# A change to a kernel

A Trainium2 kernel in raw Bass. Each change is traced through the code before it is run; then its result is given, and at the end why.

## The inputs

From the reference program:

~~~python
D_MODEL = 1024
BATCH = 1
SEQ = 2048
DEPTH = 1
EXPAND = 2
D_MIX = EXPAND * D_MODEL
D_CONV = D_MIX // 2
D_GMLP = D_MIX - D_CONV
CONV_GROUPS = 8
CONV_GROUP_DIM = D_CONV // CONV_GROUPS
GMLP_HEADS = 8
GMLP_HEAD_DIM = D_GMLP // GMLP_HEADS
CONV_WIDTH = 31
CONV_HALF = CONV_WIDTH // 2
CHUNK = 128
EPS = 1e-6
D_IN = 3 * D_CONV + 3 * D_GMLP
SPLITS = (D_CONV, 2 * D_CONV, 3 * D_CONV, 3 * D_CONV + D_GMLP, 3 * D_CONV + 2 * D_GMLP)
_first_inputs = first_inputs
_narrow_inputs = first_inputs
D_MIX_2 = D_MODEL
HYENA_WIDTH = D_MIX_2 // 2
POOL_WIDTH = D_MIX_2 - HYENA_WIDTH
HYENA_ORDER = 2
N_DIRECTIONS = 2
SHORT_CONV = 3
FILTER_EMB = 33
FILTER_BANDS = (FILTER_EMB - 1) // 2
FILTER_HIDDEN = 64
FAST_DECAY_PCT = 0.3
SLOW_DECAY_PCT = 1.5
DECAY_TARGET = 1e-2
POOL_WINDOWS = (2, 4, 8, 16)
POOL_GROUP = POOL_WIDTH // len(POOL_WINDOWS)
HYENA_IN = (HYENA_ORDER + 1) * HYENA_WIDTH
PROJ_WIDTH = HYENA_IN + HYENA_WIDTH + 2 * POOL_WIDTH
GRID_W = 64
ATT_HEADS = 8
def setup_inputs(seed=0):
    out = dict(first_inputs(seed))
    for name, value in second_inputs(seed + 1).items():
        if name != "x":
            out[name + "_2"] = value
    for name, value in third_inputs(seed + 2).items():
        if name != "x":
            out[name + "_3"] = value
    return out
def setup_inputs(seed=0):
    import zlib
    import numpy as np
    out = dict(_drawn_inputs(seed))
    spreads = {}
    factors = {'b_out_3': 8.0}
    for name, (base, spread) in spreads.items():
        noise = np.random.default_rng([zlib.crc32(name.encode()), seed]).standard_normal(out[name].shape)
        drawn = base * np.exp(spread * noise) if base else spread * noise
        out[name] = __import__('jax').numpy.asarray(drawn.astype(out[name].dtype))
    for name, factor in factors.items():
        out[name] = (out[name] * factor).astype(out[name].dtype)
    return out
~~~

## The kernel

This version passes the check below. Parts that the changes do not touch are left out, as marked.

~~~python
import math
from contextlib import ExitStack
import numpy as np
import concourse.bass as bass
from concourse import mybir
F32 = mybir.dt.float32
F32R = mybir.dt.float32r
ACT = mybir.ActivationFunctionType
ALU = mybir.AluOpType
AXX = mybir.AxisListType.X
S_LEN = 2048
D = 1024
# ... lines 13 to 20 left out
    def up(self, ev):
        self.n[0] += self.step
        if self.c.counting:
            assert ev not in self.at, ev
            self.at[ev] = self.n[0]
        assert self.at[ev] == self.n[0], ev
        return self.sem, self.step
# ... lines 28 to 34 left out
    def wait_ge(self, sem, value):
        return self
    def then_inc(self, sem, value):
        return self
# ... lines 39 to 45 left out
        self.c, self.banks = c, banks
        self.restart()
        self.bank, self.before = {}, {}
# ... lines 49 to 53 left out
        self.before[key] = self.held.get(b)
# ... lines 55 to 59 left out
def make_context(nc, ctx, A):
    c = K()
    c.nc, c.A, c.counting = nc, A, True
# ... lines 63 to 70 left out
    def dsig(name, on=None):
        return sig(name, on, 16)
    c.sig, c.dsig = sig, dsig
# ... lines 74 to 78 left out
    c.banks = Banks(c, c.P)
# ... lines 80 to 85 left out
    def view(name, off, *dims, r=False):
        n = 1
        for d in dims:
            n *= d
        assert off + n <= c.NF, (name, off, dims)
        v = nc.alloc_sbuf_tensor_at(name, [128, n], F32R if r else F32, offset=base + 4 * off, align_bytes=4)[:, :]
        if len(dims) == 2:
            return v.rearrange("p (a b) -> p a b", b=dims[1])
        if len(dims) == 3:
            return v.rearrange("p (a b c) -> p a b c", b=dims[1], c=dims[2])
        return v
    c.view = view
    c.ident = view("ident", take(128), 128)
    c.ones = view("ones", take(128), 128)
# ... lines 100 to 103 left out
    c.R0 = 1330
    c.R1 = c.R0 + 16384
    c.R2 = c.R0 + 32768
    c.HH = [view(f"hh{tb}", c.R0 + 8192 * tb, 8, 512, r=True) for tb in range(4)]
# ... lines 108 to 110 left out
    c.Y = nc.dram_tensor("y_tiles", (16, 128, S_LEN), F32, kind="Internal").ap()
    c.GD = nc.dram_tensor("g_tiles", (24, 128, S_LEN), F32, kind="Internal").ap()
    c.const_ld, c.const_ms = dsig("const_ld"), sig("const_ms")
    c.by_act, c.by_dve = sig("bank_read_by_act"), sig("bank_read_by_dve")
    c.w_raw = [dsig(f"w_raw{i}") for i in range(2)]
    c.w_hi, c.w_lo = sig("w_hi"), sig("w_lo")
    c.proj = sig("proj_done")
    c.ht_hi, c.ht_lo_dve, c.ht_lo_pool = sig("ht_hi"), sig("ht_lo_dve"), sig("ht_lo_pool")
    c.rows_tr = sig("rows_turned")
# ... lines 120 to 123 left out
    return c.by_act[key] if key in c.by_act.at else c.by_dve[key]
def take_bank(e, c, key, banks=None):
    banks = banks or c.banks
    p = banks.take(key)
    before = banks.before[key]
    if before is not None:
        e.wait_ge(*emptied(c, before))
    return p
def row(A, name):
    a = A[name]
    return a[0, :] if len(a.shape) == 2 else a
class Stream:
# ... lines 136 to 138 left out
        self.H = c.view(f"wsplit_{blk}", off + 2048, ring, 2048, r=True)
# ... lines 140 to 156 left out
    def high(self, e, n):
        c = self.c
        e.wait_ge(*c.w_raw[n % 2][self.blk, n])
        e.activation(self.H[:, n % self.ring, 0:1024], self.raw[:, n % 2, :], ACT.Copy).then_inc(*c.w_hi.up((self.blk, n)))
    def low(self, e, n):
        c = self.c
        e.wait_ge(*c.w_hi[self.blk, n])
        e.tensor_tensor(self.H[:, n % self.ring, 1024:2048], self.raw[:, n % 2, :], self.H[:, n % self.ring, 0:1024],
                        ALU.subtract).then_inc(*c.w_lo.up((self.blk, n)))
# ... lines 166 to 173 left out
    def rows(self, e, out, n, i):
        c, s = self.c, n % self.ring
        tb, j = i // 4, (i % 4) * 128
# ... lines 177 to 184 left out
def out_half(e, c, p, KT, yh, yl, WO, h, before=None):
# ... lines 186 to 193 left out
def rsqrt(e, c, out, in_, scale, chain, ev):
    e.activation(out, in_, ACT.Ln, scale=scale, bias=c.eps[:in_.shape[0], :]).then_inc(*chain.up((ev, 0)))
    e.wait_ge(*chain[ev, 0])
    return e.activation(out, out, ACT.Exp, scale=-0.5).then_inc(*chain.up((ev, 1)))
def transform_constants():
# ... lines 199 to 217 left out
    wa = np.zeros((128, 2, 128))
# ... lines 219 to 228 left out
    for b in range(32):
        for q in range(2):
            j = 2 * b + q
            re, im = slice(64 * q, 64 * q + 32), slice(64 * q + 32, 64 * q + 64)
            if j:
                th = TWO_PI * ((n2 * (j + 128 * k2)) % 4096) / 4096
                cs, sn = np.cos(th), np.sin(th)
# ... lines 236 to 246 left out
            for v in range(1, 32):
                f = 128 * v if v < 16 else 64 + 128 * (v - 16)
                row, cc = (re, 0) if v < 16 else (im, 1)
# ... lines 250 to 260 left out
    L = S_LEN
# ... lines 262 to 268 left out
    tb = np.stack([2048 - n - 32 * i for n in range(32)])
# ... lines 270 to 324 left out
def b1_layout(c):
    L = c.b1 = K()
    R0, R2, view, take = c.R0, c.R2, c.view, c.take
# ... lines 328 to 342 stand in the diff
    o = R2 + 10240
    L.AP = [view("conv_in0", o, 2080), view("conv_in1", o + 2080, 2080)]
    L.CV = view("conv_acc", o + 4160, 2048)
    L.sgt = view("b1_sig", o + 6208, 2, 512)
    L.ost = view("b1_ost", o + 7232, 2, 512)
    L.bst = view("v_stats", take(384), 16, 24)
    L.mv, L.rs = view("v_mv", take(32), 16, 2), view("v_rs", take(16), 16)
    L.s2 = view("x1_ss", take(32), 2, 16)
    L.WO = view("wo1", R0, 16, 2048, r=True)
    L.woraw = view("wo1_raw", R2 + 12288, 4, 1024)
    L.LD = view("o1_ld", R2, 4, 1024)
    L.BT, L.wsT = view("sg_bias", R2 + 4096, 8, 128), view("w_s_t", R2 + 5120, 8, 128)
    L.fg, L.gate = view("final_g", R2 + 6144, 1024), view("gate_b", R2 + 7168, 1024)
    p = [R2 + 8192, R2 + 12288]
    L.yh = [view(f"o1_yh{q}", p[q], 2, 1024, r=True) for q in range(2)]
    L.yl = [view(f"o1_yl{q}", p[q] + 2048, 2, 1024, r=True) for q in range(2)]
    L.sq = [view(f"o1_sq{q}", p[q] + 1024, 1024) for q in range(2)]
    L.red = [view(f"o1_red{q}", p[q] + 3072, 256) for q in range(2)]
    L.mu = [view(f"o1_mu{q}", p[q] + 3328, 128) for q in range(2)]
    L.rsd = [view(f"o1_rsd{q}", p[q] + 3456, 128) for q in range(2)]
    L.X, L.CB = view("o1_x", R2 + 16384, 1024), [L.LD[:, 0, :], view("o1_conv", R2 + 17408, 1024)]
    L.T = [view(f"o1_t{q}", p[q], 1024) for q in range(2)]
    L.sq0 = view("o1_sq_first", p[0] + 2048, 1024)
    L.GR = c.nc.dram_tensor("gate_row", (1024,), F32, kind="Internal").ap()
    L.VR = c.nc.dram_tensor("v_rows", (S_LEN, D), F32, kind="Internal").ap()
    L.slots, n = [], 0
    for ch in range(8):
        L.slots += [("w", n), ("w", n + 1)]
        for tb in range(4):
# ... lines 372 to 376 left out
        for tb in range(4):
# ... lines 378 to 383 left out
    L.conv, jobs = {}, []
    for at, s in enumerate(L.slots):
        many = {"glu": 4, "a": 4, "gate": 4, "bg": 2, "u": 2, "v": 6, "conv": 62}.get(s[0], 0)
        L.conv[at], jobs = jobs[:many], jobs[many:]
        if s[0] == "conv":
            jobs = [(s[1], h, j) for h in range(2) for j in range(31)]
    L.conv_rest = jobs
    L.ostr, L.sgr, L.sg_user = {}, {}, {}
# ... lines 392 to 399 left out
    L.ost_at = {n: s for s, n in L.ostr.items()}
    sig, dsig = c.sig, c.dsig
    L.par_zero, L.par_ld, L.par_tr = sig("par_zero"), dsig("par_ld"), sig("par_turned")
    L.x_ld = [dsig(f"x_ld{q}") for q in range(4)]
    L.ost_out = [dsig(f"b1_out{q}", L.x_ld[q]) for q in range(2)]
    L.wa_ld = [dsig(f"w_ada_ld{q}") for q in range(2)]
    L.brow_ld = dsig("gate_bias_ld")
    L.stat, L.scaled = sig("b1_row_stats"), sig("b1_rows_scaled")
    L.ada, L.ms_done = sig("ada_done"), sig("ada_shift_scale")
    L.gate_st = dsig("gate_row_st")
# ... lines 410 to 415 stand in the diff
    c.wo_ld, c.wo_hi, c.wo_lo_dve, c.wo_lo_pool = L.wo_ld, L.wo_hi, L.wo_lo_dve, L.wo_lo_pool
    L.mv_done, L.o_ld, L.c_ld = sig("v_mean_var"), [dsig(f"o1_ld{q}") for q in range(4)], dsig("o1_const_ld")
    L.o_act, L.o_dve, L.o_pool, L.o_pe = sig("o1_act"), sig("o1_dve"), sig("o1_pool"), sig("o1_pe")
    L.cv_ld = [L.o_ld[0], dsig("o1_conv_ld", L.brow_ld)]
    L.xin, L.x1_st = dsig("o1_x_ld"), dsig("x1_st")
def b1_sp(e, c):
    L, A = c.b1, c.A
# ... lines 423 to 437 stand in the diff
                e.wait_ge(*L.conv_step[ch, h, 30])
                e.dma_start(c.Y[ch][:, h * 1024:(h + 1) * 1024], L.CV[:, h * 1024:(h + 1) * 1024]) \
                    .then_inc(*L.cv_out[h].up(ch))
    for at, s in enumerate(L.slots):
# ... lines 442 to 447 stand in the diff
                e.wait_ge(*L.conv_step[7, 1, 30])
                e.wait_ge(*L.cv_out[0][7])
                e.wait_ge(*L.cv_out[1][7])
            for k in range(i - 2, i + 2):
                b1_wo_load(e, c, k)
# ... lines 453 to 458 stand in the diff
                b1_conv_load(e, c, 0)
                b1_gate_load(e, c, 0)
                b1_v_load(e, c, 0)
                b1_u_load(e, c, 0)
# ... lines 463 to 468 stand in the diff
        e.wait_ge(*(L.wo_lo_pool if k % 2 else L.wo_lo_dve)[1, k - 4])
    e.dma_start(L.woraw[:, k % 4, :], c.A["w_out"][0][k * 128:(k + 1) * 128, :]).then_inc(*L.wo_ld[k % 4].up((1, k)))
def by_channels(dram, i):
    return dram[:, :, i * 128:(i + 1) * 128].rearrange("k p t -> p k t")
def b1_conv_load(e, c, i):
    L = c.b1
    e.dma_start(L.CB[i % 2].rearrange("p (k t) -> p k t", k=8), by_channels(c.Y[0:8], i)).then_inc(*L.cv_ld[i % 2].up(("conv", i)))
def b1_gate_load(e, c, i):
    L = c.b1
    e.dma_start(L.LD[:, 1, :].rearrange("p (k t) -> p k t", k=8), by_channels(c.GD[0:8], i)).then_inc(*L.o_ld[1].up(i))
def b1_v_load(e, c, i):
    L = c.b1
    e.dma_start(L.LD[:, 2, :], L.VR[i * 128:(i + 1) * 128, :]).then_inc(*L.o_ld[2].up(i))
def b1_u_load(e, c, i):
    L = c.b1
    e.dma_start(L.LD[:, 3, :].rearrange("p (k t) -> p k t", k=8), by_channels(c.Y[8:16], i)).then_inc(*L.o_ld[3].up(i))
def b1_out_sp(e, c):
    L = c.b1
# ... lines 487 to 505 left out
def b1_projected(c):
    L = c.b1
    return [c.proj[1, 46, ("v", 14)], c.w_lo[1, 47], c.by_act["v", 46, 3, 14], L.bn[3, 14, 1], L.cv_out[0][7], L.cv_out[1][7],
            L.ost_out[0].end(), L.ost_out[1].end(), L.wo_lo_dve[1, 10], L.wo_lo_pool[1, 11]]
def b1_act(e, c):
    L, A, col = c.b1, c.A, c.col
    e.wait_ge(*c.const_ms["eps"])
    e.wait_ge(*L.par_zero[0])
    for tile, table in enumerate((PROWS1, PROWS2)):
        at = 0
        for name, n in table:
            e.dma_start(L.praw[at:at + n, tile, :], flat_rows(A[name])).then_inc(*L.par_ld.up(name))
            at += n
# ... lines 519 to 553 stand in the diff
                if n == 3:
                    e.wait_ge(*c.by_dve["par"])
                L.W.free(e, n, lambda m: (m, 3) if m < 40 else (m - m % 2, ("v", 14)))
                L.W.high(e, n)
        elif s[0] in ("glu", "bg"):
            kind, n, ch, tb = s
            r = L.sgr[s]
            e.wait_ge(*c.proj[1, n, tb])
# ... lines 562 to 568 stand in the diff
            if s[0] == "gate":
                kind, n, ch, tb = s
# ... lines 571 to 574 left out
                e.dma_start(c.GD[ch][:, tb * 512:(tb + 1) * 512], L.ost[:, r % 2, :]).then_inc(*L.ost_out[r % 2].up((1, r)))
            else:
# ... lines 577 to 579 left out
                e.activation(L.ost[:, r % 2, :], c.banks[s][:, :], ACT.Copy).then_inc(*c.by_act.up(s))
# ... lines 581 to 589 left out
        elif s[0] == "u":
# ... lines 591 to 593 left out
            e.dma_start(c.Y[8 + ch][:, tb * 512:(tb + 1) * 512], L.ost[:, r % 2, :]).then_inc(*L.ost_out[r % 2].up((1, r)))
    b1_out_act(e, c)
def b1_ost_free(e, c, r):
    L = c.b1
    if r >= 2:
        e.wait_ge(*L.ost_out[r % 2][1, r - 2])
        before = L.ost_at[r - 2]
# ... lines 601 to 603 left out
    L = c.b1
    e.wait_ge(*L.wo_ld[k % 4][1, k])
    e.activation(L.WO[:, k, 0:1024], L.woraw[:, k % 4, :], ACT.Copy).then_inc(*L.wo_hi.up((1, k)))
def b1_first_act(e, c, i):
    L, A = c.b1, c.A
# ... lines 609 to 625 left out
    L, q = c.b1, i % 2
# ... lines 627 to 636 left out
    L, q = c.b1, i % 2
# ... lines 638 to 647 left out
def b1_out_act(e, c):
    L, A = c.b1, c.A
    for s in b1_projected(c):
        e.wait_ge(*s)
    def high(i):
        q = i % 2
        e.wait_ge(*L.o_pool["u", i])
        e.activation(L.yh[q][:, 1, :], L.LD[:, 3, :], ACT.Copy).then_inc(*L.o_act.up(("h1", i)))
        e.wait_ge(*L.o_dve["w", i])
        if i >= 2:
            e.wait_ge(*L.o_act["x1sq", i - 2])
        e.activation(L.yh[q][:, 0, :], L.CB[q], ACT.Copy).then_inc(*L.o_act.up(("h0", i)))
    def result(i):
        s, T = L.s2[:, 0, i:i + 1], L.T[i % 2]
        e.wait_ge(*L.o_pool["x", i])
        e.activation(T, L.X, ACT.Square, accum_out=s).then_inc(*L.o_act.up(("xsq", i)))
# ... lines 664 to 667 left out
        e.activation(T, L.X, ACT.Square, accum_out=L.s2[:, 1, i:i + 1]).then_inc(*L.o_act.up(("x1sq", i)))
# ... lines 669 to 672 left out
    e.wait_ge(*L.gate_st[0])
    e.dma_start(L.gate, L.GR.partition_broadcast(128)).then_inc(*L.c_ld.up("gate"))
    e.wait_ge(*L.mv_done[15])
    rsqrt(e, c, L.rs[:, 1:16], L.mv[:, 1:16, 1:2].rearrange("p a b -> p (a b)"), 1.0, L.o_act, "rs")
    for i in range(16):
# ... lines 678 to 681 left out
        if i < 15:
            b1_norm_act(e, c, i + 1)
            high(i + 1)
    result(15)
    e.wait_ge(*L.o_act["x1sq", 15])
    rsqrt(e, c, c.rstd2, L.s2[:, 1, :], 1.0 / D, L.o_act, "rstd2")
def b1_dve(e, c):
    L, col = c.b1, c.col
    e.memset(c.ones, 1.0).then_inc(*c.const_ms.up("ones"))
    e.memset(c.eps, EPS).then_inc(*c.const_ms.up("eps"))
    e.memset(c.zb[:, :], 0.0).then_inc(*c.const_ms.up("zb"))
# ... lines 693 to 724 stand in the diff
    e.wait_ge(*L.pads[3])
    def conv(steps):
        for ch, h, j in steps:
            a, v = L.AP[ch % 2], L.CV[:, h * 1024:(h + 1) * 1024]
            if j == 0:
                e.wait_ge(*c.by_dve["a", 5 * ch + 1, ch, 3])
                if ch:
                    e.wait_ge(*L.cv_out[h][ch - 1])
                e.tensor_scalar(v, a[:, h * 1024:(h + 1) * 1024], c.convw(0, ch), cb[:, ch:ch + 1], ALU.mult, ALU.add) \
                    .then_inc(*L.conv_step.up((ch, h, 0)))
            else:
                e.wait_ge(*L.conv_step[ch, h, j - 1])
                e.scalar_tensor_tensor(v, a[:, h * 1024 + j:(h + 1) * 1024 + j], c.convw(j, ch), v, ALU.mult, ALU.add) \
                    .then_inc(*L.conv_step.up((ch, h, j)))
    for at, s in enumerate(L.slots):
        if s[0] == "a":
# ... lines 741 to 744 left out
            if ch >= 2:
                e.wait_ge(*L.conv_step[ch - 2, 1, 30])
# ... lines 747 to 753 left out
            b1_ost_free(e, c, q)
            e.tensor_tensor(L.ost[:, q % 2, :], c.banks[s][:, :], L.sgt[:, r % 2, :], ALU.mult).then_inc(*c.by_dve.up(s))
# ... lines 756 to 761 stand in the diff
            if g == 3 and i % 4 == 0 and i:
                for k in (i - 4, i - 2):
# ... lines 764 to 769 left out
def b1_wo_low(e, c, k, done):
    L = c.b1
    e.wait_ge(*L.wo_hi[1, k])
    e.tensor_tensor(L.WO[:, k, 1024:2048], L.woraw[:, k % 4, :], L.WO[:, k, 0:1024], ALU.subtract).then_inc(*done.up((1, k)))
def b1_first_dve(e, c, i):
    L = c.b1
# ... lines 776 to 794 left out
    L, q = c.b1, i % 2
# ... lines 796 to 813 left out
    L, q = c.b1, i % 2
# ... lines 815 to 839 left out
def b1_out_dve(e, c):
    L = c.b1
    for s in b1_projected(c):
        e.wait_ge(*s)
    def low(i):
        q = i % 2
        e.wait_ge(*L.o_act["h0", i])
        e.tensor_tensor(L.yl[q][:, 0, :], L.CB[q], L.yh[q][:, 0, :], ALU.subtract).then_inc(*L.o_dve.up(("l0", i)))
    def gated(i):
        e.wait_ge(*L.o_pe["out", i, 1])
        if i == 0:
            e.wait_ge(*L.c_ld["gate"])
# ... lines 852 to 862 left out
    for i in range(16):
# ... lines 864 to 869 left out
        if i < 15:
            b1_norm_dve(e, c, i + 1)
            low(i + 1)
    gated(15)
# ... lines 874 to 892 stand in the diff
        if s[0] == "v" and s[2] == 3 and s[3] == 10:
# ... lines 894 to 896 left out
    def low(i):
        q, ug = i % 2, L.LD[:, 3, :]
        e.wait_ge(*L.o_act["h1", i])
        e.tensor_tensor(L.yl[q][:, 1, :], ug, L.yh[q][:, 1, :], ALU.subtract).then_inc(*L.o_pool.up(("l1", i)))
    low(0)
# ... lines 902 to 910 left out
def b1_units(e, c, i):
    L = c.b1
# ... lines 913 to 916 left out
def b1_pe(e, c):
    L = c.b1
    e.wait_ge(*c.const_ld["pair"])
    e.wait_ge(*c.const_ms["zb"])
    p = take_bank(e, c, "par")
# ... lines 922 to 954 stand in the diff
            p = take_bank(e, c, s)
            e.wait_ge(*c.w_lo[1, n])
# ... lines 957 to 959 left out
            L.W.cols(e, p, n, tb).then_inc(*c.proj.up((1, n, tb)))
        elif s[0] == "v":
            kind, n, g, i = s
            p = take_bank(e, c, s)
# ... lines 964 to 969 stand in the diff
        e.wait_ge(*s)
    for i in range(16):
# ... lines 972 to 981 left out
        for h in range(2):
            p = take_bank(e, c, ("out", 1, i, h))
            t = out_half(e, c, p, 16, lambda k: L.yh[q][:, k // 8, (k % 8) * 128:(k % 8) * 128 + 128],
                         lambda k: L.yl[q][:, k // 8, (k % 8) * 128:(k % 8) * 128 + 128], L.WO, h, before if h == 0 else None)
# ... lines 986 to 991 stand in the diff
        e.wait_ge(*L.c_ld["ws"])
        wsr = L.X.rearrange("p (a b) -> p a b", b=128)
        for g in range(2):
            p = take_bank(e, c, ("wsT", g))
# ... lines 996 to 998 left out
    elif i == 6:
        for g in range(2):
            p = take_bank(e, c, ("sum", g))
            e.wait_ge(*c.by_act["wsT", g])
            e.matmul(p[:, :], c.ones, L.wsT[:, 4 * g:4 * g + 4, :], start=True, stop=True).then_inc(*L.o_pe.up(("sum", g)))
    elif i == 8:
        b1_means(e, c, 0)
def b1_means(e, c, i):
    L = c.b1
    p = take_bank(e, c, ("st", i))
    e.wait_ge(*L.o_dve["red", i, 1])
    e.matmul(p[:, 0:256], c.ones, L.red[i % 2], start=True, stop=True).then_inc(*L.o_pe.up(("st", i)))
# ... lines 1011 to 1017 left out
def ht_load(e, c, blk, X, tok, rows, tiles):
    for i in tiles:
        if i >= 8:
            e.wait_ge(*c.rows_tr[blk, 8 * (i // 4 - 2) + 7])
        e.wait_ge(*tok(i))
        e.dma_start(rows[:, i % 8, :], X[i * 128:(i + 1) * 128, :]).then_inc(*c.row_ld[i % 8].up((blk, i)))
def ht_pe(e, c, blk, rows, ready):
    for tb in range(4):
# ... lines 1026 to 1032 left out
def b2_layout(c):
    L = c.b2 = K()
    R0, R2, view, sig, dsig = c.R0, c.R2, c.view, c.sig, c.dsig
# ... lines 1036 to 1038 left out
    L.W = Stream(c, 2, R2, 3, [(w_in, q * 128) for q in cols], lambda n: 1)
    o = R2 + 8192
    L.rows = view("b2_rows", o, 8, 1024)
    L.B = [view(f"b2_b{i}", o + 2064 * i, 2064) for i in range(4)]
    L.ost = view("b2_ost", o + 8256, 4, 512)
    L.ec = view("edge_counts", o + 10304, 4, 16)
    at_pw = c.take(512)
    L.pw = view("pool_w", at_pw, 4, 128)
    L.WF, L.Z, L.H = view("mlp_w", o + 8256, 3, 128), view("mlp_z", o + 8640, 512), view("mlp_h", o + 9152, 512)
    L.V, L.Q, L.fc = view("mlp_v", o + 9664, 512), view("mlp_q", at_pw, 512), view("mlp_fc", o + 10304, 8)
    L.GG = c.nc.dram_tensor("filter_hidden", (128, S_LEN), F32, kind="Internal").ap()
    L.slots = []
# ... lines 1051 to 1076 left out
    L.ostr = {}
# ... lines 1078 to 1080 left out
    B = c.b1
    L.pw_ld, L.ec_ld = dsig("pool_w_ld", B.wa_ld[0]), dsig("edge_ld", B.wa_ld[1])
    L.scaled = sig("b2_rows_scaled", B.scaled)
    L.pads, L.pool_step, L.taps = sig("b2_pads", B.pads), sig("pool_step"), sig("taps")
    L.mixed, L.turned = sig("pool_mixed", B.par_tr), sig("time_turned")
    L.st_out = dsig("time_out", B.cv_out[0])
    L.zero, L.m_ld, L.z_ld0, L.g_st = sig("mlp_zero"), dsig("mlp_ld"), dsig("mlp_z_ld", B.wa_ld[0]), dsig("hidden_st", B.par_ld)
    L.mlp_pe, L.mlp_dve, L.mlp_act = sig("mlp_pe"), sig("mlp_dve"), sig("mlp_act")
    L.TT, L.ST = L.B[2][:, 0:2048], L.B[3][:, 0:2048]
    o = R0 + 49929
    at_w = [R0, R0 + 2048, R0 + 4096, R0 + 30720, R0 + 32768, R0 + 34816, R0 + 10240, R0 + 12288]
    L.WO, L.woraw = [view(f"wo2_{k}", a, 2048, r=True) for k, a in enumerate(at_w)], [view(f"wo2_raw{k}", a, 2048) for k, a in enumerate(at_w)]
    L.ZT, L.YP = [view("y2_z0", R0 + 14336, 2, 2048), view("y2_z1", R0 + 22528, 2, 2048)], [view("y2_p0", R0 + 36864, 2, 2048), view("y2_p1", R0 + 6144, 2, 2048)]
    L.UT = [view("y2_u0", R0 + 18432, 2, 2048), view("y2_u1", R0 + 43008, 2, 2048)]
    L.yh, L.yl = [view(f"o2_yh{q}", R0 + 26624 + 2048 * q, 1024, r=True) for q in range(2)], [view(f"o2_yl{q}", R0 + 27648 + 2048 * q, 1024, r=True) for q in range(2)]
    L.yg, L.T, L.junk = view("o2_gated", R0 + 40960, 512), view("o2_t", R0 + 41472, 1024), view("o2_junk", R0 + 42496, 512)
    L.sq, L.pg = view("o2_sq", R0 + 47104, 1024), view("post_g", R0 + 48128, 1024)
    L.X = view("o2_x", R0 + 49152, 2, 1024)
    L.sm = view("o2_sum", c.base, 2, 128)
    L.st = view("o2_st", c.take(16), 2, 8)
    L.hb, L.tb, L.sb = Banks(c, [(c.P[0], c.P[1]), (c.P[2], c.P[3]), (c.P[4], c.P[5])]), Banks(c, [c.P[6]]), Banks(c, [c.P[7]])
    L.o_act, L.o_dve, L.o_pool, L.o_pe = sig("o2_act"), sig("o2_dve"), sig("o2_pool"), sig("o2_pe")
def o2_signals(c):
    L, B, H = c.b2, c.b1, c.hy
# ... lines 1105 to 1117 left out
def mlp_loads(c):
    L, A = c.b2, c.A
# ... lines 1120 to 1127 left out
def b2_sp(e, c):
    L, A = c.b2, c.A
# ... lines 1130 to 1377 left out
JOBS = [(0, 0), (0, 1), (1, 0), (1, 1), (0, 2), (0, 3), (1, 2), (1, 3)]
def hy_layout(c):
# ... lines 1380 to 1395 left out
    L.SH = [c.nc.dram_tensor(f"sh{i}", (32, 128, 128), F32, kind="Internal").ap() for i in range(3)]
    L.gen_ld, L.ld, L.wx_ld, L.wi_ld = dsig("hy_gen_ld", c.b2.m_ld), dsig("hy_const_ld", c.b1.par_ld), dsig("hy_big_ld"), dsig("hy_wi_ld", c.b1.c_ld)
    L.dr_ld, L.dec_ld, L.dr_add = dsig("hy_d_ld"), [dsig(f"hy_dec_ld{r}") for r in range(2)] + [dsig("hy_dec_ld2", c.b1.cv_out[1]), dsig("hy_dec_ld3", c.b1.wa_ld[1])], sig("hy_d_added")
    B = c.b1
# ... lines 1400 to 1422 left out
def hy_sp(e, c):
    L, A = c.hy, c.A
# ... lines 1425 to 1432 left out
    def dec_load(i, groups):
        cs = slice(JOBS[i][1] * 128, (JOBS[i][1] + 1) * 128)
# ... lines 1435 to 1446 left out
    def d_load(i):
        if i:
            e.wait_ge(*L.pe["binv", i - 1, 7])
# ... lines 1450 to 1461 left out
    for i in range(8):
# ... lines 1463 to 1465 left out
        e.dma_start(L.GT[:, :], c.GD[8 + 4 * (od + 1) + ch]).then_inc(*L.g_ld.up(i))
        if i < 6:
            dec_load(i + 2, range(4))
        if 1 <= i < 7 and JOBS[i + 1][0] == 0:
            u_load(i + 1)
# ... lines 1471 to 1477 stand in the diff
        rows = L.SH[2].rearrange("b q n -> (b q) n").rearrange("(p m) n -> p m n", m=32)
        for g in range(4):
            e.dma_start(L.T2[:, 8 * g:8 * g + 8, :], rows[:, 8 * g:8 * g + 8, :]).then_inc(*L.b_ld[g].up(i))
# ... lines 1481 to 1486 stand in the diff
        e.dma_start(dst, src).then_inc(*L.ld.up(n))
# ... lines 1488 to 1505 left out
    def phase(name, i):
        od, ch = JOBS[i]
        cs = slice(ch * 128, (ch + 1) * 128)
        if name == "kgen":
            ak_free(i, "kgen")
            for g in range(8):
                e.wait_ge(*L.pe["wk", i, g])
                e.activation(flat(L.AK[:, 4 * g:4 * g + 4, :]), c.banks["wk", i, g][:, :], ACT.Copy).then_inc(*c.by_act.up(("wk", i, g)))
            rows = L.SH[0].rearrange("b q n -> (b q) n").rearrange("(p m) n -> p m n", m=32)
# ... lines 1515 to 1522 left out
        elif name == "da":
# ... lines 1524 to 1530 left out
            rows = L.SH[1].rearrange("b q n -> (b q) n").rearrange("(p m) n -> p m n", m=32)
# ... lines 1532 to 1539 left out
        elif name == "kspec":
            for g in range(1, 8, 2):
# ... lines 1542 to 1545 left out
                for h in range(2):
                    hs = slice(64 * h, 64 * h + 64)
# ... lines 1548 to 1565 left out
def hy_dve(e, c):
    L = c.hy
    def phase(name, i):
# ... lines 1569 to 1590 left out
        elif name == "kspec":
            for g in range(0, 8, 2):
# ... lines 1593 to 1596 left out
                for h in range(2):
                    hs = slice(64 * h, 64 * h + 64)
# ... lines 1599 to 1635 left out
def hy_pe(e, c):
# ... lines 1637 to 1639 left out
    def phase(name, i):
        od, ch = JOBS[i]
        cs = slice(ch * 128, (ch + 1) * 128)
# ... lines 1643 to 1673 left out
        elif name == "db":
            for g in range(8):
# ... lines 1676 to 1682 left out
                t.then_inc(*L.pe.up(("db", i, g)))
        elif name == "binv":
            for g in range(8):
# ... lines 1686 to 1692 left out
                t.then_inc(*L.pe.up(("binv", i, g)))
        elif name == "ainv":
            for g in range(4):
                e.wait_ge(*L.b_ld[g][i])
            for jg in range(4):
                p = take_bank(e, c, ("ai", i, jg))
                for e_ in range(2):
                    n2 = 16 * e_ + 4 * jg
# ... lines 1701 to 1730 stand in the diff
        e.wait_ge(*c.wo_hi[2, k])
        e.scalar_tensor_tensor(L.WO[k][:, 1024:2048], L.woraw[k][:, 1024:2048], o2_gain(c, k), L.WO[k][:, 0:1024], ALU.mult, ALU.subtract) \
            .then_inc(*c.wo_lo_dve.up((2, k)))
def o2_gain(c, k):
    return c.col(("norm_h_g_2", "norm_p_g_2")[k // 4])[:, k % 4:k % 4 + 1]
def tile_rows(X, i):
# ... lines 1737 to 1745 stand in the diff
        if i >= 2:
            e.wait_ge(*L.x2_st[i % 2][i - 2])
        e.dma_start(L.X[:, i % 2, :], tile_rows(c.X1, i)).then_inc(*L.x_ld[i % 2].up(i))
    for i in range(2):
        x_ld(i)
    for i in range(16):
        e.wait_ge(*L.o_pool[i])
        e.dma_start(tile_rows(c.X2, i), L.X[:, i % 2, :]).then_inc(*L.x2_st[i % 2].up(i))
        if i + 2 < 16:
            x_ld(i + 2)
def o2_act(e, c):
    L = c.b2
    for k in range(8):
        e.wait_ge(*L.wo_ld[k][k])
        e.activation(L.WO[k][:, 0:1024], L.woraw[k][:, 1024:2048], ACT.Copy, scale=o2_gain(c, k)).then_inc(*c.wo_hi.up((2, k)))
    def prep(i):
        b = i % 2
        if i < 1:
            for r in range(2):
                e.wait_ge(*L.yp_ld[r][1])
# ... lines 1766 to 1770 left out
        for r in range(2):
            y = L.YP[r].rearrange("p k (n j) -> p j k n", j=16)[:, i, :, :]
            hs = slice(512 + 256 * r, 768 + 256 * r)
            e.activation(L.yh[b][:, hs].rearrange("p (k n) -> p k n", k=2), y, ACT.Copy).then_inc(*L.o_act.up(("hi", i, 1 + r)))
            e.activation(L.sq[:, hs].rearrange("p (k n) -> p k n", k=2), y, ACT.Square).then_inc(*L.o_act.up(("sq", i, 1 + r)))
        e.wait_ge(*c.by_dve["turn2", i])
        e.activation(L.yh[b][:, 0:512], L.yg, ACT.Copy).then_inc(*L.o_act.up(("hi", i, 0)))
# ... lines 1778 to 1806 left out
def o2_dve(e, c):
    L = c.b2
    def gate(i):
# ... lines 1810 to 1813 left out
        for r in range(2):
            e.wait_ge(*L.z_ld[r][1])
            z = L.ZT[r].rearrange("p q (n j) -> p j q n", j=16)[:, i, :, :]
            hs = slice(256 * r, 256 * r + 256)
# ... lines 1818 to 1821 left out
    def low(i):
        b = i % 2
        for r in range(2):
            y = L.YP[r].rearrange("p k (n j) -> p j k n", j=16)[:, i, :, :]
            hs = slice(512 + 256 * r, 768 + 256 * r)
            e.wait_ge(*L.o_act["hi", i, 1 + r])
            e.tensor_tensor(L.yl[b][:, hs].rearrange("p (k n) -> p k n", k=2), y, L.yh[b][:, hs].rearrange("p (k n) -> p k n", k=2), ALU.subtract) \
                .then_inc(*L.o_dve.up(("lo", i, 1 + r)))
        e.wait_ge(*L.o_act["hi", i, 0])
        e.wait_ge(*c.by_dve["turn2", i])
        e.tensor_tensor(L.yl[b][:, 0:512], L.yg, L.yh[b][:, 0:512], ALU.subtract).then_inc(*L.o_dve.up(("lo", i, 0)))
        e.wait_ge(*L.o_act["sq", i, 0])
        if i:
            e.wait_ge(*L.o_pe["sum", i - 1])
        e.tensor_reduce(L.sm[:, :, :], L.sq.rearrange("p (g k n) -> p g n k", g=2, k=4), AXX, ALU.add).then_inc(*L.o_dve.up(("sum", i)))
    def both(i, h):
        st, hs = L.st[:, i % 2, :], slice(512 * h, 512 * h + 512)
# ... lines 1839 to 1882 left out
def o2_pe(e, c):
    L = c.b2
    def turn(i):
        p = take_bank(e, c, ("turn2", i), L.tb)
        for q in range(4):
            t = e.transpose(p[:, q * 128:(q + 1) * 128], L.UT[q // 2][:, q % 2, i * 128:(i + 1) * 128], c.ident)
        t.then_inc(*L.o_pe.up(("turn", i)))
# ... lines 1890 to 1924 left out
def b3_layout(c):
    L = c.b3 = K()
    view, sig, dsig, R0 = c.view, c.sig, c.dsig, c.R0
# ... lines 1928 to 1967 left out
    def dram(name, *shape):
        return c.nc.dram_tensor(name, shape, F32, kind="Internal").ap()
# ... lines 1970 to 1977 left out
    H, B1, B2 = c.hy, c.b1, c.b2
# ... lines 1979 to 2186 left out
def levels(L, n):
    tb, hd, d, h_ = L.units[n]
    s, out = n % 2, []
    for B, X in ((128, L.X[0]), (64, L.X[1]), (32, L.X[2])):
        h = B // 2
        qs, ks = (slice(h, B), slice(0, h)) if d == 0 else (slice(0, h), slice(h, B))
# ... lines 2193 to 2209 left out
def b3_sp(e, c):
    L, A = c.b3, c.A
# ... lines 2212 to 2262 left out
    def visit_values(v, g):
        pr, groups, g0, g1 = L.visits[v]
        s, cs = v % 2, slice(pr * 128, (pr + 1) * 128)
# ... lines 2266 to 2418 left out
def b3_act(e, c):
# ... lines 2420 to 2446 left out
    def element(n):
        tb, hd, d, h = L.units[n]
        s, qs = n % 2, n % 4
# ... lines 2450 to 2557 left out
def b3_dve(e, c):
# ... lines 2559 to 2625 left out
    def element(n):
        tb, hd, d, h = L.units[n]
        s, qs = n % 2, n % 4
# ... lines 2629 to 3117 left out
def kernel(**inputs):
# ... lines 3119 to 3126 left out
    for name, a in arrays.items():
        A[name[3:]] = nc.dram_tensor(name, a.shape, mybir.dt.from_np(a.dtype), kind="ExternalInput").ap()
# ... lines 3129 to 3132 left out
~~~

## The check

Each version is built for the chip and then run in the instruction-level simulator with its race detector on. The run must end, and the outputs must be finite and agree with the reference within bounds. A version can fail by a data race, a semaphore race, a deadlock, NaN or inf, wrong values, a read of memory that it has not written, or a refusal by the build. The simulator fills memory that was never written with NaN and refuses most reads of bytes that still belong to an earlier tile.

## Change 1, to the kernel above

~~~diff
--- before.py
+++ after.py
@@ -328,15 +328,16 @@
     param_cols(c)
     L.ss, L.rstd = view("b1_ss", take(16), 16), view("b1_rstd", take(16), 16)
     L.ms, L.cs = view("b1_ms", take(16), 16), view("b1_cs", take(8), 8)
-    L.rows = [view(f"b1_x{i}", R0 + 3 * 8192 + i * 1024, 1024) for i in range(8)] + \
-             [view(f"b1_x{8 + i}", R2 + 10240 + i * 1024, 1024) for i in range(8)]
-    L.wa = view("w_ada", R0, 6, 8, 512)
+    L.rows = [view(f"b1_x{i}", R0 + 16384 + i * 1024, 1024) for i in range(16)]
+    L.wa = view("w_ada", R0, 4, 8, 512)
+    L.xt = [view(f"x_t{tb}", o, 8, 512) for tb, o in enumerate((R2 + 10240, R2 + 14336, R0 + 16384, R0 + 24576))]
+    L.wg = [view(f"w_gate{q}", R2 + 1024 * q, 8, 128) for q in range(2)]
     w_in = c.A["w_in"][0]
     tiles = [(w_in, col * 128) for ch in range(8) for col in (8 + ch, ch, 16 + ch, 40 + ch, 24 + ch)] + \
             [(w_in, 4096 + g * 128) for g in range(8)]
     L.W = Stream(c, 1, R2, 4, tiles, lambda n: 2 if n > 40 and n % 2 else 1)
     L.srow = view("ada_row", R2 + 2048, 2048)
-    L.grow, L.brow = view("gate_row_sb", R2 + 4096, 1024), view("gate_bias", R2 + 5120, 1024)
+    L.grow, L.brow = view("gate_row_sb", R2 + 10240, 1024), view("gate_bias", R2 + 11264, 1024)
     L.tmp = view("ht_tmp", R2 + 6144, 4, 512)
     L.junk = view("b1_junk", R2 + 6144, 1024)
     L.praw = view("par_raw", R2 + 8192, 4, 128)
@@ -410,6 +411,8 @@
     L.pads = sig("conv_pads")
     L.conv_step = sig("conv_step")
     L.cv_out = [dsig(f"conv_out{h}") for h in range(2)]
+    L.x_in = [dsig(f"x_in{q}", s) for q, s in enumerate(L.cv_out + L.x_ld[2:4])]
+    L.ws_ld = [dsig(f"w_scale_ld{q}", s) for q, s in enumerate(L.wa_ld + [L.brow_ld, L.gate_st])]
     L.bn = sig("v_stats_done")
     L.wo_ld = [dsig(f"wo_ld{r}") for r in range(4)]
     L.wo_hi, L.wo_lo_dve, L.wo_lo_pool = sig("wo_hi"), sig("wo_lo_dve"), sig("wo_lo_pool")
@@ -423,15 +426,12 @@
     e.dma_start(c.ident, A["k_ident"]).then_inc(*c.const_ld.up("ident"))
     e.dma_start(c.pair[:, :, :], A["k_pair"]).then_inc(*c.const_ld.up("pair"))
     w_ada = A["w_ada"][0]
-    for n in range(6):
-        e.dma_start(L.wa[:, n, :, :], w_ada[:, n * 512:(n + 1) * 512].rearrange("(k p) n -> p k n", p=128)) \
-            .then_inc(*L.wa_ld[n // 4].up(n))
+    for i in range(8):
+        e.dma_start(L.rows[i], A["x"][0][i * 128:(i + 1) * 128, :]).then_inc(*L.x_in[i // 4].up(i))
+    for n in range(4):
+        e.dma_start(L.wa[:, n, :, :], w_ada[:, n * 512:(n + 1) * 512].rearrange("(k p) n -> p k n", p=128)).then_inc(*L.ws_ld[n].up(n))
     L.W.load(e, 0)
     L.W.load(e, 1)
-    e.wait_ge(*L.ada[("row", 3)])
-    e.dma_start(L.brow[0:1, :], A["b_ada"][0:1, 2048:3072]).then_inc(*L.brow_ld.up(0))
-    e.wait_ge(*c.by_dve["gate", 1])
-    e.dma_start(L.GR.rearrange("(o n) -> o n", o=1), L.grow[0:1, :]).then_inc(*L.gate_st.up(0))
     def conv_out(steps):
         for ch, h, j in steps:
             if j == 30:
@@ -442,6 +442,11 @@
         if s[0] == "w":
             for n in L.W.todo[s[1]]:
                 L.W.load(e, n + 2)
+        if s[0] == "v" and s[2] == 2:
+            b1_gate_part(e, c, s[3] // 2)
+        if s[0] == "v" and s[2] == 3 and s[3] == 2:
+            e.wait_ge(*c.by_dve["gate", 7])
+            e.dma_start(L.GR.rearrange("(o n) -> o n", o=1), L.grow[0:1, :]).then_inc(*L.gate_st.up(0))
         if s[0] == "v" and s[2] == 3 and s[3] % 4 == 2:
             i = s[3]
             if i == 2:
@@ -453,6 +458,7 @@
             if i == 2:
                 e.wait_ge(*c.proj[1, 44, ("v", 14)])
                 e.wait_ge(*c.w_lo[1, 47])
+                e.wait_ge(*L.ada["gate", 7])
                 r = L.ostr["v", 46, 3, 0]
                 for q in (r - 1, r):
                     e.wait_ge(*L.ost_out[q % 2][1, q])
@@ -463,6 +469,15 @@
         conv_out(L.conv[at])
     conv_out(L.conv_rest)
     b1_out_sp(e, c)
+def b1_gate_part(e, c, q):
+    L = c.b1
+    if q == 0:
+        e.wait_ge(*L.conv_step[7, 1, 30])
+        e.dma_start(L.brow[0:1, :], c.A["b_ada"][0:1, 2048:3072]).then_inc(*L.brow_ld.up(0))
+        e.wait_ge(*c.w_lo[1, 47])
+    if q >= 2:
+        e.wait_ge(*L.ada["gate", q - 2])
+    e.dma_start(L.wg[q % 2], c.A["w_ada"][0][:, 2048 + 128 * q:2176 + 128 * q].rearrange("(k p) n -> p k n", p=128)).then_inc(*L.wa_ld[q % 2].up(q))
 def b1_wo_load(e, c, k):
     L = c.b1
     if k >= 4:
@@ -519,35 +534,47 @@
     cw = A["conv_w"].rearrange("l w o (t p) -> (l w o t) p", p=128)
     e.dma_start(L.praw[0:124, 2, :], cw[0:124, :]).then_inc(*L.par_ld.up("cw0"))
     e.dma_start(L.praw[0:124, 3, :], cw[124:248, :]).then_inc(*L.par_ld.up("cw1"))
-    for i in range(16):
-        e.dma_start(L.rows[i], A["x"][0][i * 128:(i + 1) * 128, :]).then_inc(*L.x_ld[i // 4].up(i))
+    for i in range(8, 16):
+        e.dma_start(L.rows[i], A["x"][0][i * 128:(i + 1) * 128, :]).then_inc(*L.x_in[i // 4].up(i))
+    def squares(h):
+        for i in range(8 * h, 8 * h + 8):
+            e.wait_ge(*L.x_in[i // 4][i - i % 4 + 3])
+            if i:
+                e.wait_ge(*L.stat["sq", i - 1])
+            e.activation(L.junk, L.rows[i], ACT.Square, accum_out=L.ss[:, i:i + 1]).then_inc(*L.stat.up(("sq", i)))
+        e.wait_ge(*L.stat["sq", 8 * h + 7])
+        hs = slice(8 * h, 8 * h + 8)
+        rsqrt(e, c, L.rstd[:, hs], L.ss[:, hs], 1.0 / D, L.stat, ("rstd", h))
+    def ada_row(n):
+        e.wait_ge(*L.ada["mm", n])
+        e.activation(L.srow[0:1, n * 512:(n + 1) * 512], c.banks["ada", n][0:1, :], ACT.Copy).then_inc(*c.by_act.up(("ada", n)))
+    def turned(tb):
+        for n in range(8 * tb, 8 * tb + 8, 2):
+            e.wait_ge(*c.rows_tr[1, n])
+            e.activation(L.xt[tb][:, n % 8, :], c.banks["ht", 1, n][:, :], ACT.Copy).then_inc(*c.by_act.up(("ht", 1, n)))
     e.wait_ge(*c.by_dve["par"])
     e.activation(L.cs, col("c"), ACT.Silu).then_inc(*L.stat.up("cs"))
-    for i in range(16):
-        e.wait_ge(*L.x_ld[i // 4][i - i % 4 + 3])
-        if i:
-            e.wait_ge(*L.stat["sq", i - 1])
-        e.activation(L.junk, L.rows[i], ACT.Square, accum_out=L.ss[:, i:i + 1]).then_inc(*L.stat.up(("sq", i)))
-    e.wait_ge(*L.stat["sq", 15])
-    rsqrt(e, c, L.rstd, L.ss, 1.0 / D, L.stat, "rstd")
-    for n in range(4):
-        e.wait_ge(*L.ada["mm", n])
-        e.activation(L.srow[0:1, n * 512:(n + 1) * 512], c.banks["ada", n][0:1, :], ACT.Copy).then_inc(*c.by_act.up(("ada", n)))
-    for tb in range(4):
-        if tb == 2:
-            e.wait_ge(*L.ada["gate", 1])
-        for k in range(8):
-            n = 8 * tb + k
-            e.wait_ge(*c.by_dve["ht", 1, n])
-            e.activation(c.HH[tb][:, k, :], L.tmp[:, n % 4, :], ACT.Copy).then_inc(*c.ht_hi.up((1, n)))
+    squares(0)
+    ada_row(0)
+    turned(0)
+    ada_row(1)
+    squares(1)
+    turned(1)
+    ada_row(2)
+    ada_row(3)
+    turned(2)
+    turned(3)
+    e.wait_ge(*L.ada["rows"])
+    for n in range(2):
+        L.W.high(e, n)
+    for n in range(32):
+        e.wait_ge(*L.ms_done["h", n])
+        e.activation(c.HH[n // 8][:, n % 8, :], L.tmp[:, n % 4, :], ACT.Copy).then_inc(*c.ht_hi.up((1, n)))
     for s in L.slots:
         if s[0] == "w":
             for n in L.W.todo[s[1]]:
-                if n == 0:
-                    e.wait_ge(*L.ada["row", 3])
-                if n == 1:
-                    e.wait_ge(*L.gate_st[0])
-                    e.wait_ge(*c.by_dve["gate", 1])
+                if n < 2:
+                    continue
                 if n == 2:
                     e.wait_ge(*c.ht_lo_dve[1, 30])
                     e.wait_ge(*c.ht_lo_pool[1, 31])
@@ -562,7 +589,7 @@
             if r >= 2:
                 e.wait_ge(*c.by_dve[L.sg_user[r - 2]])
             if r == 0:
-                e.wait_ge(*c.rows_tr[1, 31])
+                e.wait_ge(*L.ms_done["h", 15])
             e.activation(L.sgt[:, r % 2, :], c.banks[s][:, :], ACT.Sigmoid if kind == "glu" else ACT.Silu).then_inc(*c.by_act.up(s))
         elif s[0] in ("gate", "v"):
             r = L.ostr[s]
@@ -693,32 +720,40 @@
     e.memset(L.praw[:, :, :], 0.0).then_inc(*L.par_zero.up(0))
     e.wait_ge(*L.par_tr[3])
     e.tensor_copy(c.pcol[:, :, :].rearrange("p a b -> p (a b)"), c.banks["par"][:, :]).then_inc(*c.by_dve.up("par"))
-    e.wait_ge(*L.stat["rstd", 1])
-    for i in range(16):
-        e.tensor_scalar(L.rows[i], L.rows[i], L.rstd[:, i:i + 1], None, ALU.mult).then_inc(*L.scaled.up(i))
+    def scaled(h):
+        e.wait_ge(*L.stat[("rstd", h), 1])
+        for i in range(8 * h, 8 * h + 8):
+            e.tensor_scalar(L.rows[i], L.rows[i], L.rstd[:, i:i + 1], None, ALU.mult).then_inc(*L.scaled.up(i))
+    def turned(tb):
+        for n in range(8 * tb + 1, 8 * tb + 8, 2):
+            e.wait_ge(*c.rows_tr[1, n])
+            e.tensor_copy(L.xt[tb][:, n % 8, :], c.banks["ht", 1, n][:, :]).then_inc(*c.by_dve.up(("ht", 1, n)))
+    scaled(0)
+    turned(0)
+    scaled(1)
+    turned(1)
+    turned(2)
     ba = col("b_ada")
-    e.wait_ge(*L.ada["row", 3])
+    e.wait_ge(*L.ada["rows"])
     e.wait_ge(*c.by_dve["par"])
     e.tensor_tensor(L.ms, c.banks["adac"][:, 0:16], ba[:, 0:16], ALU.add).then_inc(*c.by_dve.up("adac"))
     e.wait_ge(*c.by_dve["adac"])
     e.scalar_tensor_tensor(L.ms[:, 8:16], L.ms[:, 8:16], 1.0, col("norm_g"), ALU.add, ALU.mult).then_inc(*L.ms_done.up(0))
     e.wait_ge(*L.ms_done[0])
     for tb in range(4):
-        if tb == 2:
-            e.wait_ge(*L.brow_ld[0])
-            for n in range(2):
-                e.wait_ge(*L.ada["gate", n])
-                e.tensor_tensor(L.grow[0:1, n * 512:(n + 1) * 512], c.banks["gate", n][0:1, :],
-                                L.brow[0:1, n * 512:(n + 1) * 512], ALU.add).then_inc(*c.by_dve.up(("gate", n)))
+        if tb == 0:
+            turned(3)
         for k in range(8):
             n = 8 * tb + k
-            e.wait_ge(*c.rows_tr[1, n])
+            e.wait_ge(*(c.by_dve if n % 2 else c.by_act)["ht", 1, n])
             if n >= 4:
                 e.wait_ge(*(c.ht_lo_pool if n % 2 else c.ht_lo_dve)[1, n - 4])
-            e.tensor_scalar(L.tmp[:, n % 4, :], c.banks["ht", 1, n][:, :], L.ms[:, 8 + k:9 + k], L.ms[:, k:k + 1],
-                            ALU.mult, ALU.add).then_inc(*c.by_dve.up(("ht", 1, n)))
+            e.tensor_scalar(L.tmp[:, n % 4, :], L.xt[tb][:, k, :], L.ms[:, 8 + k:9 + k], L.ms[:, k:k + 1],
+                            ALU.mult, ALU.add).then_inc(*L.ms_done.up(("h", n)))
             if k % 2 == 0:
                 e.wait_ge(*c.ht_hi[1, n])
+                if n == 24:
+                    e.wait_ge(*c.rows_tr[1, 31])
                 e.tensor_tensor(c.HL[tb][:, k, :], L.tmp[:, n % 4, :], c.HH[tb][:, k, :], ALU.subtract) \
                     .then_inc(*c.ht_lo_dve.up((1, n)))
     cb = col("conv_b")
@@ -756,6 +791,12 @@
         elif s[0] == "v":
             kind, n, g, i = s
             r = L.ostr[s]
+            if (g == 2 and i) or (g == 3 and i == 0):
+                q = (i // 2 if g == 2 else 8) - 1
+                qs = slice(128 * q, 128 * q + 128)
+                e.wait_ge(*L.brow_ld[0])
+                e.wait_ge(*L.ada["gate", q])
+                e.tensor_tensor(L.grow[0:1, qs], c.banks["gate", q][0:1, 0:128], L.brow[0:1, qs], ALU.add).then_inc(*c.by_dve.up(("gate", q)))
             e.wait_ge(*c.by_act[s])
             for h in range(2):
                 e.bn_stats(L.bst[:, i + h, 6 * g:6 * g + 6], L.ost[:, r % 2, h * 256:(h + 1) * 256]).then_inc(*L.bn.up((g, i, h)))
@@ -874,19 +915,24 @@
     result(15)
 def b1_pool(e, c):
     L = c.b1
+    for n in range(2):
+        L.W.low(e, n)
     for tb in range(4):
         for k in range(1, 8, 2):
             n = 8 * tb + k
             e.wait_ge(*c.ht_hi[1, n])
+            if tb == 3:
+                e.wait_ge(*c.rows_tr[1, 31])
             e.tensor_tensor(c.HL[tb][:, k, :], L.tmp[:, n % 4, :], c.HH[tb][:, k, :], ALU.subtract).then_inc(*c.ht_lo_pool.up((1, n)))
-    e.wait_ge(*c.rows_tr[1, 31])
+    e.wait_ge(*L.ms_done["h", 15])
     for q, (a, b) in enumerate(((0, 15), (2063, 2080))):
         for h in range(2):
             e.memset(L.AP[h][:, a:b], 0.0).then_inc(*L.pads.up(2 * q + h))
     for s in L.slots:
         if s[0] == "w":
             for n in L.W.todo[s[1]]:
-                L.W.low(e, n)
+                if n >= 2:
+                    L.W.low(e, n)
         if s[0] == "v" and s[2] == 3 and s[3] % 4 == 0 and s[3]:
             for k in (s[3] - 3, s[3] - 1):
                 b1_wo_low(e, c, k, L.wo_lo_pool)
@@ -922,33 +968,33 @@
     e.wait_ge(*L.par_ld["cw1"])
     for t in range(4):
         e.transpose(p[:, t * 128:(t + 1) * 128], L.praw[:, t, :], c.ident).then_inc(*L.par_tr.up(t))
-    pc = take_bank(e, c, "adac")
     e.wait_ge(*L.stat["cs"])
-    e.wait_ge(*L.wa_ld[0][3])
-    for n in range(4):
+    def ada(n):
         p = take_bank(e, c, ("ada", n))
+        e.wait_ge(*L.ws_ld[n][n])
         for k in range(8):
             t = e.matmul(p[0:1, :], L.cs[:, k:k + 1], L.wa[:, n, k, :], start=k == 0, stop=k == 7)
         t.then_inc(*L.ada.up(("mm", n)))
-        e.wait_ge(*c.by_act["ada", n])
-        for q in range(4):
-            t = e.matmul(pc[:, 4 * n + q:4 * n + q + 1], L.srow[0:1, (4 * n + q) * 128:(4 * n + q + 1) * 128], c.ones[0:1, 0:1],
-                         start=True, stop=True)
-        t.then_inc(*L.ada.up(("row", n)))
-    for tb in range(4):
-        if tb == 2:
-            e.wait_ge(*L.wa_ld[1][5])
-            for n in range(2):
-                p = take_bank(e, c, ("gate", n))
-                for k in range(8):
-                    t = e.matmul(p[0:1, :], L.cs[:, k:k + 1], L.wa[:, 4 + n, k, :], start=k == 0, stop=k == 7)
-                t.then_inc(*L.ada.up(("gate", n)))
+    def turn(tb):
         e.wait_ge(*L.scaled[4 * tb + 3])
         for k in range(8):
             p = take_bank(e, c, ("ht", 1, 8 * tb + k))
             for j in range(4):
                 t = e.transpose(p[:, j * 128:(j + 1) * 128], L.rows[4 * tb + j][:, k * 128:(k + 1) * 128], c.ident)
             t.then_inc(*c.rows_tr.up((1, 8 * tb + k)))
+    ada(0)
+    turn(0)
+    ada(1)
+    turn(1)
+    ada(2)
+    ada(3)
+    turn(2)
+    pc = take_bank(e, c, "adac")
+    e.wait_ge(*c.by_act["ada", 3])
+    for n in range(16):
+        t = e.matmul(pc[:, n:n + 1], L.srow[0:1, n * 128:(n + 1) * 128], c.ones[0:1, 0:1], start=True, stop=True)
+    t.then_inc(*L.ada.up("rows"))
+    turn(3)
     for s in L.slots:
         if s[0] in ("glu", "a", "gate", "bg", "u"):
             kind, n, ch, tb = s
@@ -964,6 +1010,8 @@
             e.wait_ge(*c.w_lo[1, n + 1])
             L.W.rows(e, p[:, 0:256], n, i)
             L.W.rows(e, p[:, 256:512], n, i + 1).then_inc(*c.proj.up((1, n, ("v", i))))
+            if (g == 2 and i) or (g == 3 and i == 0):
+                b1_gate_row(e, c, (i // 2 if g == 2 else 8) - 1)
             if g == 3:
                 b1_first_pe(e, c, i)
     for s in b1_projected(c):
@@ -986,6 +1034,13 @@
             t.then_inc(*L.o_pe.up(("out", i, h)))
             if h == 0 and i == 0:
                 b1_means(e, c, 1)
+def b1_gate_row(e, c, q):
+    L = c.b1
+    p = take_bank(e, c, ("gate", q))
+    e.wait_ge(*L.wa_ld[q % 2][q])
+    for k in range(8):
+        t = e.matmul(p[0:1, 0:128], L.cs[:, k:k + 1], L.wg[q % 2][:, k, :], start=k == 0, stop=k == 7)
+    t.then_inc(*L.ada.up(("gate", q)))
 def b1_first_pe(e, c, i):
     L = c.b1
     if i == 4:
@@ -1471,7 +1526,7 @@
         if i < 7:
             d_load(i + 1)
         else:
-            o2_early_loads(e, c)
+            o2_more_loads(e, c)
         if i:
             e.wait_ge(*L.pe["ainv", i - 1, 3])
         e.wait_ge(*L.b_st[i, 3])
@@ -1481,6 +1536,8 @@
         if i < 6:
             dec_load(i + 2, range(4, 8))
             k_load(i + 2)
+        if i == 6:
+            o2_early_loads(e, c)
 def hy_act(e, c):
     L, A = c.hy, c.A
     for n, (dst, src) in enumerate([(L.WK, A["k_wk"]), (flat(L.WA), A["k_wa"]), (flat(L.WAI), A["k_wai"]), (L.sg, A["k_sg"])]):
@@ -1701,30 +1758,28 @@
                     t = e.matmul(p[:, :], L.WAI[:, e_, :], flat(L.T2[:, n2:n2 + 4, :]), start=e_ == 0, stop=e_ == 1)
                 t.then_inc(*L.pe.up(("ainv", i, jg)))
     hy_phases(phase)
+def o2_weights(e, c, k):
+    L = c.b2
+    e.dma_start(L.woraw[k][:, 1024:2048], c.A["w_out_2"][0][k * 128:(k + 1) * 128, :]).then_inc(*L.wo_ld[k].up(k))
 def o2_early_loads(e, c):
-    L, H, A = c.b2, c.hy, c.A
-    def weights(k):
-        e.dma_start(L.woraw[k][:, 1024:2048], A["w_out_2"][0][k * 128:(k + 1) * 128, :]).then_inc(*L.wo_ld[k].up(k))
+    L, H = c.b2, c.hy
     e.wait_ge(*H.pe["ks", 7, 7])
     for k in range(3):
-        weights(k)
-    e.wait_ge(*H.pe["db", 7, 7])
-    for k in range(3, 6):
-        weights(k)
+        o2_weights(e, c, k)
     e.wait_ge(*H.a_st[7, 3])
     for q in range(2):
         e.wait_ge(*H.y_st[q].end())
         e.dma_start(L.UT[0][:, q, :], c.GD[4 + q]).then_inc(*L.u_ld.up(q))
+def o2_more_loads(e, c):
+    L, H = c.b2, c.hy
+    e.wait_ge(*H.pe["db", 7, 7])
+    for k in range(3, 6):
+        o2_weights(e, c, k)
     e.wait_ge(*H.prod[7, 7])
     for k in range(6, 8):
-        weights(k)
+        o2_weights(e, c, k)
     for q in range(2):
         e.dma_start(L.ZT[0][:, q, :], c.GD[q]).then_inc(*L.z_ld[0].up(q))
-    e.wait_ge(*H.pe["binv", 7, 7])
-    for q in range(2):
-        e.dma_start(L.ZT[1][:, q, :], c.GD[2 + q]).then_inc(*L.z_ld[1].up(q))
-    for q in range(2):
-        e.dma_start(L.YP[0][:, q, :], c.Y[4 + q]).then_inc(*L.yp_ld[0].up(q))
 def o2_weights_low(e, c):
     L = c.b2
     for k in range(8):
@@ -1737,9 +1792,13 @@
     return X.rearrange("(n j) d -> j n d", j=16)[i]
 def o2_sp(e, c):
     L, H, A = c.b2, c.hy, c.A
+    e.wait_ge(*H.pe["binv", 7, 7])
     e.wait_ge(*H.b_st[7, 3])
+    for r in range(2):
+        for q in range(2):
+            e.dma_start(L.YP[r][:, q, :], c.Y[4 + 2 * r + q]).then_inc(*L.yp_ld[r].up(q))
     for q in range(2):
-        e.dma_start(L.YP[1][:, q, :], c.Y[6 + q]).then_inc(*L.yp_ld[1].up(q))
+        e.dma_start(L.ZT[1][:, q, :], c.GD[2 + q]).then_inc(*L.z_ld[1].up(q))
     e.wait_ge(*c.by_dve["ai", 7, 3])
     e.dma_start(L.pg, A["post_norm_g_2"][0, :].partition_broadcast(128)).then_inc(*L.pg_ld.up(0))
     def x_ld(i):
~~~

### Trace

**Step 1. The hunks.**
- Layout: `L.rows` becomes 16 tiles at R0+16384. `L.wa` shrinks to 4. New `L.xt` and `L.wg`. `grow`/`brow` move to R2+10240 and R2+11264.
- Signals: `x_in` on `cv_out` and `x_ld[2:4]`; `ws_ld` on `wa_ld`, `brow_ld`, `gate_st`.
- SP: x rows 0-7 loaded first, gate weights in eighths during g == 2, GR store at ("v",46,3,2), a wait on `ada["gate",7]`.
- ACT, DVE, Pool, PE: transposes copied raw into `xt`, then scaled to `tmp`; tiles 0 and 1 split early; `ada` rows interleaved; `b1_gate_row` added.
- Hyena end: `o2_early_loads` moves to i == 6, `o2_more_loads` to i == 7, the `YP`/`ZT[1]` loads to `o2_sp`.

**Step 2. Rows, xt, HH, HL.** HH[tb] starts at R0+8192·tb, 4096 words. HL's line is left out; the stride leaves R0+8192·tb+4096. xt[2] is R0+16384..20480, which is rows 0-3 and HH[2]. xt[3] is R0+24576..28672, rows 8-11 and HH[3].
Does xt[2] overwrite rows still in use? Its first write waits `rows_tr[1,16]`, and `turn(0)`, the reader of rows 0-3, precedes it on PE, whose matmuls complete in program order. xt[3] waits `rows_tr[1,24]`, after `turn(2)`. HH[2][k] is written after `ms_done["h", n]`, whose instruction read xt[2][k]. HL[3] covers rows 12-15, and both writers wait `rows_tr[1,31]`. wa lies in R0..R0+16384, and HH[0] follows `ada["rows"]`. All closed.

**Step 3. Banks, assuming the round-robin order of takes over eight.** par 0, ada0 1, ht0-7 2..9, ada1 10, ht8-15 11..18, ada2 19, ada3 20, ht16-23 21..28, adac 29, ht24-31 30..37.
- Take 9 needs ada0: ACT `ada_row(0)` precedes `turned(0)`.
- Take 10 needs ht0: ACT `turned(0)`.
- Take 19 needs ht8: ACT `turned(1)`, behind `squares(1)`, which needs only x loads.
- Take 20 needs ht9: DVE `turned(1)` after `scaled(1)`.
- Take 27 needs ada2, drained before `turned(2)`.
- Take 29 needs ht16, in ACT `turned(2)`.
- Take 37 needs adac: DVE reads it after `ada["rows"]`, ahead of its own `turned(3)`.
No cycle.

**Step 4. Early splits.** H slot 0 is R2+2048..4096, the bytes of `srow`; ACT waits `ada["rows"]`, so PE has read it. Slot 1 is R2+4096..6144, vacated by `grow`. `tmp` at R2+6144 is slot 2, guarded by n == 2's waits on `ht_lo`. `praw` is slot 3, guarded by `by_dve["par"]`. Pool's `low` for n < 2 waits `w_hi`. Nothing collides here.

**Step 5. xt[0], xt[1] against AP, CV, sgt, ost.** They span R2+10240..18432. Pads and the first `sgt` write wait `ms_done["h",15]`. ACT has waited on all 32 `h` events before any slot, and DVE waits `pads[3]`, which Pool raises after its wait on `ms_done["h",15]`. Ordered.

**Step 6. Semaphores.** `x_in[q]` takes four DMAs and every wait is for the fourth; the Trainium skill's DMA page warns that with several in flight a wait for a lower count can pass early. `ws_ld[0]` is one increment, and `wa_ld[0]` resumes only after `w_lo[1,47]`. Within a stream, part q waits `ada["gate", q-2]`, which followed its own load. The event key (("rstd",h),1) matches what `rsqrt` raises.

**Step 7. Gate parts, run by hand.** At (g2, i=0) SP waits `conv_step[7,1,30]` and `w_lo[1,47]`. Conv 7 has 62 steps, 32 of them in its gate, bg and u slots and then six per v slot, so they end in g0. When tile 47 is split is set by `todo`, whose lines are left out; the lambda with 2 for odd n suggests slot 45, before g2. At i=2 PE runs gate 0. At i=14 SP loads part 7 after gate 5 (PE slot i=12), and PE runs gate 6. At (g3, 0) PE runs gate 7, and DVE adds it. No cycle shows. `wg` lies over the raw slots, free after `w_lo[1,47]`. `LD` later overlays `wg`, and the added `e.wait_ge(*L.ada["gate", 7])` covers that.

**Step 8. Where do `grow` and `brow` lie now?** `grow` is R2+10240..11264, `brow` R2+11264..12288. AP[0] is finished by then. `woraw` starts at R2+12288, clear.
`p[0]` is R2+8192, so `L.sq0 = view("o1_sq_first", p[0] + 2048, 1024)` is R2+10240..11264: exactly `grow`. `L.red[0]` is R2+11264..11520, inside `brow`. `yl[0]` covers both.
`brow` is read by DVE only, last at (g3, 0), and SP waits `by_dve["gate", 7]` before it issues tile 0's conv load, so a `red` write behind that load follows it.

**Step 9. Who holds back a write to sq0 until the GR store has read `grow`?** `sq0` sits just above the live ring (slot 3 ends at R2+10240) and `b1_first_pe` at i == 8 calls `b1_means(0)`, waiting `o_dve["red",0,1]`. So tile 0's squares appear to be taken during g3, at or before slot 8. The GR store is issued by SP in slot (g3, 2): `e.dma_start(L.GR..., L.grow[0:1, :]).then_inc(*L.gate_st.up(0))`. Its own increment is on `gate_st[0]`.
Printed waits on `gate_st[0]`: the old one in ACT's n == 1 branch is removed, and the one left is in `b1_out_act`, after `b1_projected`. `b1_projected` does not list it. SP goes on in the same slot to `b1_conv_load(e, c, 0)` with waits on proj, w_lo, ada, ost_out, none on `gate_st`. A square of `CB[0]` would thus be ordered behind the conv load's semaphore only. The Trainium skill's DMA page says two DMAs through one engine or queue are not ordered. The code itself waits `cv_out` before an SP load over bytes that an SP store reads.
The lines of `b1_first_act` and `b1_first_dve` are left out and unchanged; nothing printed suggests that they wait on `gate_st`, since `grow` lay elsewhere and was guarded by the removed wait. The suspicion stays open, on partition 0 of R2+10240.

**Step 10. Hyena end.** At the end of i == 6 SP waits `ks[7,7]`, `a_st[7,3]` and `y_st` ends. Could these need iteration 7's loads? The printed ones are GT and T2 for job 7, used by its `ainv` and gating. Earlier the same `y_st` wait stood before T2's load, so it cannot depend on job 7's result. GT(7) before `ks[7,7]` has no printed dependence. `ZT[1]` and `YP[0]` keep `binv[7,7]` and gain `b_st[7,3]`, and `YP[1]` stays behind both. `z_ld` and `yp_ld` are still counted on SP. No fault shows.

**Step 11. Weighing.** The early phases are ordered throughout. The one gap is the GR store's read of `grow` against the first write of `sq0`, where the removed `gate_st` wait has no printed successor early enough. Timing may leave the values right, but a race detector judges order. The deciding lines for `sq0` are unseen, so a pass remains possible. The forecast is a data race on those bytes.

Verdict before the run: it fails with a data race (chance of passing: 45 in 100).

### Result

The version passed the check.

## Why change 1 passed

A near version deadlocked:

~~~text
DeadlockException: Deadlock detected!
simulate(): machine quiescent with 47 timeline(s) still parked — deadlock:
  core 0 I-25149: parked on SemWait { wait: SyncWait { sync_type: semaphore, id: 107, ant_name: Some("w_lo"), wait_mode: sem_ge_imm, wait_value: Some(1), wait_reg: None }, receive_overhead_ns: 0 }
  core 0 I-28044: parked on SemWait { wait: SyncWait { sync_type: semaphore, id: 112, ant_name: Some("rows_turned"), wait_mode: sem_ge_imm, wait_value: Some(7), wait_reg: None }, receive_overhead_ns: 8 }
[cut]
~~~

From that version to this one:

~~~diff
--- before.py
+++ after.py
@@ -969,5 +969,4 @@
     for t in range(4):
         e.transpose(p[:, t * 128:(t + 1) * 128], L.praw[:, t, :], c.ident).then_inc(*L.par_tr.up(t))
-    pc = take_bank(e, c, "adac")
     e.wait_ge(*L.stat["cs"])
     def ada(n):
@@ -991,4 +990,5 @@
     ada(3)
     turn(2)
+    pc = take_bank(e, c, "adac")
     e.wait_ge(*c.by_act["ada", 3])
     for n in range(16):
~~~

The place most easily broken is the PSUM bank cycle on PE, because `take_bank` makes a bank's new user wait until its last holder is emptied. That rule is in the code.

In this version `pc = take_bank(e, c, "adac")` stands after `turn(2)`. Counting takes from 0 over eight banks, adac is take 29 and needs only ht16, which ACT empties in `turned(2)`. The next user of its bank is ht31, take 37, by which time `ada["rows"]` has fired and DVE can read adac before its `turned(3)`.

In the near version adac is take 1, ada0 take 2, ht0 to ht5 takes 3 to 8, and ht6 take 9, on adac's bank. Emptying adac needs DVE's `by_dve.up("adac")`, behind `ada["rows"]`, which PE issues only after `turn(2)`. PE therefore waits on itself. The message fits: one wait is parked on `rows_turned` at 7, and ht6 is the seventh turn, so `e.wait_ge(*c.rows_tr[1, n])` in ACT's `turned(0)` at n = 6 never passes. The wait on `w_lo` at 1 follows, as `L.W.high` comes after `ada["rows"]`; its issuer is not named (likely SP's load of a later tile).

On a chip. No chip run of this version is shown, and a pass in the simulator leaves that open.

The trace in hindsight. Step 9 and step 11 went wrong. Step 3 had already counted the takes of this version correctly, with adac at 29, and closed the real risk.

Step 9 took the missing printed wait on `gate_st[0]` before `sq0` as an open race, "ordered behind the conv load's semaphore only", and step 11 made it the forecast. The run reports no race there. The overlap of `grow` and `sq0` at R2+10240 is real, and the instructions that write `sq0` were inferred from a name and from `b1_means`, not read. The pass says only that the detector found none unordered. The printed code supported "not settled", not a race, while every other printed hazard had closed, so the weight belonged on a pass.

The remaining counts hold: xt[2] against rows 0-3, HL[3] against rows 12-15, and takes 9, 10, 19, 20, 27 and 37.

To carry over. When a change moves a bank take earlier or later among round-robin takes, count the takes to the bank's next user and check that the drain of its holder does not itself need a later instruction of the taking engine.
